# A change to a kernel

A Trainium2 kernel in Tile. Each change is traced through the code before it is run; then its result is given, and at the end why.

## The inputs

From the reference program:

~~~python
D_MODEL = 1024
BATCH = 1
SEQ = 1024
DEPTH = 2
MEM_TOKENS = 256
N_MIXERS = 2
MIX_WIDTH = 2 * D_MODEL
XATTN_WIDTH = MIX_WIDTH // 4
TOKEN_WIDTH = MIX_WIDTH - XATTN_WIDTH
XATTN_HEADS = 4
XATTN_HEAD_DIM = XATTN_WIDTH // XATTN_HEADS
S5_GROUP = 16
S5_STATE = 64
S5_GROUPS = TOKEN_WIDTH // S5_GROUP
GDN_HEAD_DIM = 128
GDN_V_HEADS = TOKEN_WIDTH // GDN_HEAD_DIM
GDN_QK_HEADS = GDN_V_HEADS // 2
GDN_QK_WIDTH = GDN_QK_HEADS * GDN_HEAD_DIM
CONV_WIDTH = 4
CHUNK = 64
NORM_EPS = 1e-6
S5_IN = 2 * TOKEN_WIDTH + 2 * XATTN_WIDTH
GDN_IN = 2 * GDN_QK_WIDTH + TOKEN_WIDTH + 2 * GDN_V_HEADS + TOKEN_WIDTH + 2 * XATTN_WIDTH
kernel_name = "hybrid_s5_gdn_xattn_trunk"
_first_inputs = setup_inputs
_narrow_inputs = setup_inputs
~~~

The reference program's inputs, by name, type and shape:

~~~text
x: float32 [1, 1024, 1024]
mem: float32 [1, 256, 1024]
norm_w: float32 [2, 1024]
w_out: float32 [2, 2048, 1024]
mem_norm_w: float32 [2, 1024]
w_mem_kv: float32 [2, 1024, 1024]
s5_w_in: float32 [1, 1024, 4096]
s5_lambda_re: float32 [1, 96, 64]
s5_lambda_im: float32 [1, 96, 64]
s5_log_step: float32 [1, 96]
s5_b_re: float32 [1, 96, 64, 16]
s5_b_im: float32 [1, 96, 64, 16]
s5_c_re: float32 [1, 96, 16, 64]
s5_c_im: float32 [1, 96, 16, 64]
s5_d: float32 [1, 1536]
s5_w_glu: float32 [1, 1536, 1536]
s5_b_glu: float32 [1, 1536]
gdn_w_in: float32 [1, 1024, 5656]
gdn_conv_w: float32 [1, 4, 3072]
gdn_a_log: float32 [1, 12]
gdn_dt_bias: float32 [1, 12]
gdn_norm_w: float32 [1, 128]
final_norm_w: float32 [1024]
~~~

## The kernel

This version passes the check below. Parts that the changes do not touch are left out, as marked.

~~~python
import math
from contextlib import ExitStack
from functools import partial
import concourse.bass as bass
import concourse.tile as tile
from concourse import mybir
from concourse._compat import with_exitstack
from concourse.masks import make_identity
F32 = mybir.dt.float32
F32R = mybir.dt.float32r
I32 = mybir.dt.int32
AF = mybir.ActivationFunctionType
ALU = mybir.AluOpType
MUL, ADD, SUB = ALU.mult, ALU.add, ALU.subtract
AX = mybir.AxisListType.X
PSUM = bass.MemoryType.PSUM
DRAM = bass.MemoryType.DRAM
MAGIC = 12582912.0
EPS = 1e-6
L = 1024
KD = 8
TAU = 8
NG = 96
class Kern:
    def __init__(self, tc, A, out):
        self.tc, self.nc, self.A, self.out = tc, tc.nc, A, out
        self.v, self.act, self.pe, self.pool = self.nc.vector, self.nc.scalar, self.nc.tensor, self.nc.gpsimd
        self.n = 0
    def tl(self, pool, shape, name, dt=F32, bufs=None):
        kw = {"bufs": bufs} if bufs else {}
        return pool.tile(list(shape), dt, name=name, tag=name, **kw)
    def once(self, pool, shape, name, dt=F32):
        self.n += 1
        return pool.tile(list(shape), dt, name=f"{name}_{self.n}", bufs=1)
    def dma(self, out, in_):
        self.nc.sync.dma_start(out=out, in_=in_)
    def tt(self, out, a, b, op, eng=None):
        (eng or self.v).tensor_tensor(out=out, in0=a, in1=b, op=op)
    def ts(self, out, a, s1, op0, s2=None, op1=None, eng=None):
        if op1 is None:
            (eng or self.v).tensor_scalar(out=out, in0=a, scalar1=s1, scalar2=None, op0=op0)
        else:
            (eng or self.v).tensor_scalar(out=out, in0=a, scalar1=s1, scalar2=s2, op0=op0, op1=op1)
    def stt(self, out, a, s, b, op0, op1):
        self.v.scalar_tensor_tensor(out=out, in0=a, scalar=s, in1=b, op0=op0, op1=op1)
    def split(self, src, hi, lo, eng=None):
        self.act.copy(hi, src)
        self.tt(lo, src, hi.bitcast(F32), SUB, eng)
# ... lines 49 to 56 left out
        for _ in range(3):
# ... lines 58 to 62 left out
    def mm3(self, ps, w, r, start, stop):
        (wh, wl), (rh, rl) = w, r
        mm = self.pe.matmul
        mm(ps, lhsT=wh, rhs=rh, start=start, stop=False)
        mm(ps, lhsT=wh, rhs=rl, start=False, stop=False)
        mm(ps, lhsT=wl, rhs=rh, start=False, stop=stop)
    def weight(self, src, cols=128, nk=8):
        raw = self.ring.tile([128, nk, cols], F32, name="wraw", tag="wraw")
        hi = self.ring.tile([128, nk, cols], F32R, name="whi", tag="whi")
        lo = self.ring.tile([128, nk, cols], F32R, name="wlo", tag="wlo")
        with self.tc.high_priority(offset=self.ahead):
            self.nc.scalar.dma_start(out=raw, in_=src)
            self.split(raw, hi, lo, self.wlo_eng)
        return hi, lo
    def project(self, pieces, rhs, n=512, m=128):
        at = (lambda c, k, s: rhs[k][c][:, s]) if isinstance(rhs, list) else (lambda c, k, s: rhs[c][:, k, s])
        toks = rhs[0][0].shape[1] if isinstance(rhs, list) else rhs[0].shape[2]
        nh = toks // n
        ps = [self.pp.tile([128, n], F32, name="pp", tag="pp") for _ in range(nh)]
        K = sum(p.shape[1] for p in pieces)
        k = 0
        for p in pieces:
            hi, lo = self.weight(p, cols=p.shape[2], nk=p.shape[1])
            for j in range(p.shape[1]):
                for h in range(nh):
                    s = slice(h * n, h * n + n)
                    self.mm3(ps[h][0:m], (hi[:, j], lo[:, j]), (at(0, k, s), at(1, k, s)),
                             k == 0, k == K - 1)
                k += 1
        return ps
    def constants(self, cp):
        v = self.v
        self.ident = self.once(cp, (128, 128), "ident")
        make_identity(self.nc, self.ident)
        self.ones = self.once(cp, (128, 128), "ones")
        v.memset(self.ones, 1.0)
        for nm, shape in (("nw", (128, 2, 8)), ("mnw", (128, 2, 8)), ("fnw", (128, 8)),
                          ("s5_d", (128, 12)), ("b_glu", (128, 12)), ("conv_w", (128, 24, 4)),
                          ("gnw", (128, 1))):
            t = self.once(cp, shape, nm)
            self.dma(t, self.A[nm])
            setattr(self, nm, t)
    def square_sum(self, wp, acc, x, first, bufs=2, eng=None):
        if first:
            self.act.activation(acc, x, AF.Square)
            return
        sq = self.tl(wp, x.shape, "sq", bufs=bufs)
        if eng is not None:
            self.tt(sq, x, x, MUL, eng)
        else:
            self.act.activation(sq, x, AF.Square)
        self.tt(acc, acc, sq, ADD)
    def rstd_cols(self, wp, acc, nch, name):
        nt = acc.shape[1] // 128
        ss = self.pa.tile([128, 512], F32, name="ps_a", tag="ps_a")
        for t in range(nt):
            self.pe.matmul(ss[:, t:t + 1], lhsT=acc[:, 128 * t:128 * t + 128], rhs=self.ones[:, 0:1],
                           start=True, stop=True)
        var = self.tl(wp, (128, nt), name + "v", bufs=1)
        self.ts(var, ss[:, 0:nt], 1.0 / nch, MUL, EPS, ADD)
        return self.rsqrt(wp, var, (128, nt), name)
    def on_partitions(self, wp, cols, name):
        out = []
        nt = cols.shape[1]
        for t0 in range(0, nt, 4):
            n = min(4, nt - t0)
            rb = self.pa.tile([128, 512], F32, name="ps_a", tag="ps_a")
            for t in range(n):
                dg = self.tl(wp, (128, 128), name + "dg", bufs=2)
                self.ts(dg, self.ident, cols[:, t0 + t:t0 + t + 1], MUL)
                self.pe.matmul(rb[:, 128 * t:128 * t + 128], lhsT=self.ones, rhs=dg, start=True, stop=True)
            out.append(rb[:, 0:128 * n])
        return out
    def rows_to(self, dst, halves):
        o = 0
        for r in halves:
            self.act.copy(dst[:, o:o + r.shape[1]], r)
            o += r.shape[1]
    def weighted(self, x, w, hi, lo):
        self.act.activation(hi, x, AF.Copy, scale=w)
        self.stt(lo, x, w, hi.bitcast(F32), MUL, SUB)
    def memory(self, wp):
        mt = self.once(wp, (128, 8, 256), "memT")
        acc = self.once(wp, (128, 256), "macc")
        for k in range(8):
            self.dma(mt[:, k], self.A["memT"][k])
            self.square_sum(wp, acc, mt[:, k], k == 0)
        mcol = self.rstd_cols(wp, acc, 1024, "mn")
        mrow = self.once(wp, (128, 256), "mrow")
        self.rows_to(mrow, self.on_partitions(wp, mcol, "mn"))
        for layer in range(2):
# ... lines 154 to 156 left out
            for ct in range(8):
                ps, = self.project([self.A["w_kv"][layer, ct]], (hh, hl), n=256)
                t = self.tl(wp, (128, 256), "kvt", bufs=2)
                self.tt(t, ps, mrow, MUL)
                if ct >= 4:
                    pt = self.pa.tile([128, 512], F32, name="ps_a", tag="ps_a")
# ... lines 163 to 166 left out
                self.dma(self.kvd[layer][ct], t)
    def scaled(self, out, ps, rb, fn=None):
        n = ps[0].shape[1]
        for i, p in enumerate(ps):
            s = slice(n * i, n * i + n)
            with self.tc.high_priority(offset=self.ahead):
                self.tt(out[:, s], p, rb[:, s], MUL)
        if fn is not None:
            self.act.activation(out, out, fn)
    def attention_inputs(self, h, wq, wg, rhs, wp):
        for w, dst, fn in ((wq, self.qx[h], None), (wg, self.gx[h], AF.Silu)):
            t = self.tl(wp, (128, L), "pj")
            self.scaled(t, self.project([w], rhs), rhs[2], fn)
            self.dma(dst, t)
    def attention(self, layer, h, half, ap, dst):
        scale = 128 ** -0.5
        hs = slice(512 * half, 512 * half + 512)
        kv = []
        for o in (0, 4):
            raw = self.tl(ap, (128, 256), f"kvr{o}")
            self.dma(raw, self.kvd[layer][o + h])
            kv.append([self.tl(ap, (128, 256), f"kv{o}{i}", F32R) for i in "hl"])
            self.split(raw, *kv[-1])
        (kh, kl), (vh, vl) = kv
        q, sg = self.tl(ap, (128, 512), "q"), self.tl(ap, (128, 512), "sg")
        self.dma(q, self.qx[h][:, hs])
        self.dma(sg, self.gx[h][:, hs])
        qh, ql = self.tl(ap, (128, 512), "qh", F32R), self.tl(ap, (128, 512), "ql", F32R)
        self.split(q, qh, ql)
        pr = self.tl(ap, (128, 4, 256), "pr")
        mx, sm = self.tl(ap, (128, 4), "mx"), self.tl(ap, (128, 4), "sm")
        for t2 in range(2):
            sc = self.pa.tile([128, 2, 256], F32, name="ps_a", tag="ps_a")
            for j in range(2):
                t = 2 * t2 + j
                s = slice(128 * t, 128 * t + 128)
                self.mm3(sc[:, j], (qh[:, s], ql[:, s]), (kh, kl), True, True)
            m = mx[:, 2 * t2:2 * t2 + 2]
            self.v.tensor_reduce(out=m, in_=sc, axis=AX, op=ALU.max)
            self.ts(m, m, -scale, MUL)
            for j in range(2):
                t = 2 * t2 + j
                self.act.activation(pr[:, t], sc[:, j], AF.Exp, bias=mx[:, t:t + 1], scale=scale,
                                    accum_out=sm[:, t:t + 1])
        self.v.reciprocal(out=sm, in_=sm)
        for t in range(4):
            self.ts(pr[:, t], pr[:, t], sm[:, t:t + 1], MUL)
        ph, pl = self.tl(ap, (128, 2, 512), "ph", F32R), self.tl(ap, (128, 2, 512), "pl", F32R)
        for b in range(2):
            pt = self.pa.tile([128, 512], F32, name="ps_a", tag="ps_a")
            for t in range(4):
                self.pe.transpose(pt[:, 128 * t:128 * t + 128], pr[:, t, 128 * b:128 * b + 128], self.ident)
            self.act.copy(ph[:, b], pt)
            self.tt(pl[:, b], pt, ph[:, b].bitcast(F32), SUB)
        po = self.pa.tile([128, 512], F32, name="ps_a", tag="ps_a")
        for b in range(2):
            d = slice(128 * b, 128 * b + 128)
            self.mm3(po, (vh[:, d], vl[:, d]), (ph[:, b], pl[:, b]), b == 0, b == 1)
        yx = self.tl(ap, (128, 512), "yx")
        self.tt(yx, po, sg, MUL)
        self.dma(dst[:, hs], yx)
    def s5_parameters(self, pool, tmp):
        nc, v, tt, ts, stt, A = self.nc, self.v, self.tt, self.ts, self.stt, self.A
        f = math.factorial
        def T(shape=(128, NG), dt=F32):
            return self.once(tmp, shape, "s5t", dt)
        def P(name, shape=(128, NG)):
            t = self.once(pool, shape, "s5" + name)
            setattr(self, "s5" + name, t)
            return t
# ... lines 237 to 308 left out
        BR, BI, CR, CI = P("BR", (128, NG, 8)), P("BI", (128, NG, 8)), P("CR", (128, NG, 9)), P("CI", (128, NG, 9))
# ... lines 310 to 353 left out
    def s5_groups(self, ct, wp):
        nc, v, act, pe, tt, ts = self.nc, self.v, self.act, self.pe, self.tt, self.ts
        pl = self.pool
        ud, yd = self.ud[ct], self.yd[ct]
        def T(name, shape, bufs=None):
            return self.tl(wp, shape, name, F32, bufs)
        def PA():
            return self.pa.tile([128, 4, 128], F32, name="ps_a", tag="ps_a")
        U = T("U", (128, 8, 128))
# ... lines 363 to 366 left out
        M = self.s5M[ct % 2]
# ... lines 368 to 371 left out
        for hf in range(2):
# ... lines 373 to 375 left out
        for t, src in ((y, yd), (u, ud)):
            self.dma(t.rearrange("c (t k) -> c t k", t=TAU), src.rearrange("t c k -> c t k"))
        self.stt(y, u, self.s5_d[:, ct:ct + 1], y, MUL, ADD)
        act.activation(y, y, AF.Gelu_apprx_tanh)
        self.dma(self.gy[ct], y)
    def s5_maps(self, ct, hf, wp, bcs8, ks):
        nc, v, act, pe, tt, ts = self.nc, self.v, self.act, self.pe, self.tt, self.ts
        pl = self.pool
        def T(name, shape, bufs=None):
            return self.tl(wp, shape, name, F32, bufs)
        def PA():
            return self.pa.tile([128, 4, 128], F32, name="ps_a", tag="ps_a")
        if True:
# ... lines 389 to 392 left out
            def bc(t):
                return t[:, ga:gb].unsqueeze(2).broadcast_to([128, 4, 16])
# ... lines 395 to 400 left out
            def pw(t, k):
                return t[:, ga:gb].unsqueeze(3).broadcast_to([128, 4, k, 16])
            def mt(t, k):
                return t.unsqueeze(2).broadcast_to([128, 4, k, 16])
# ... lines 405 to 424 left out
            def gf(t):
                return t[:, ga:gb].unsqueeze(2).broadcast_to([128, 4, 128])
# ... lines 427 to 434 left out
            SC = 6.283184
# ... lines 436 to 438 left out
    def s5_scan(self, ct, hf, wp, U, M, ys, ei, er, wb, wc):
        v, act, pe, tt = self.v, self.act, self.pe, self.tt
        ga = 8 * ct + 4 * hf
        def T(name, shape, bufs=None):
            return self.tl(wp, shape, name, F32, bufs)
        def PA():
            return self.pa.tile([128, 4, 128], F32, name="ps_a", tag="ps_a")
        if True:
# ... lines 447 to 463 left out
            S = T("vs", (128, 4, 128))
# ... lines 465 to 474 left out
    def hidden(self, hp):
        return (self.once(hp, (128, KD, L), "hh", F32R), self.once(hp, (128, KD, L), "hl", F32R),
                self.once(hp, (128, L), "hr"))
    def layer1(self):
        tc, A = self.tc, self.A
        P = partial(tc.tile_pool, reuse_waits="tile")
        with P(name="h1", bufs=1) as hp:
            h = self.hidden(hp)
            with P(name="s5p", bufs=1, side="right") as sp:
                with P(name="s5tmp", bufs=1, side="right") as tmp, P(name="mem", bufs=1, side="right") as mp:
                    with P(name="ld1", bufs=1, side="right") as wp:
                        acc = self.once(wp, (128, L), "acc")
                        for k in range(KD):
                            x = self.tl(wp, (128, L), "x", bufs=4)
                            self.dma(x, A["xT"][k])
                            self.weighted(x, self.nw[:, 0, k:k + 1], h[0][:, k], h[1][:, k])
                            self.square_sum(wp, acc, x, k == 0, eng=self.pool if k in (3, 5, 7) else None)
                        col = self.rstd_cols(wp, acc, 1024, "n1")
                        self.rows_to(h[2], self.on_partitions(wp, col, "n1"))
                        for i in range(2):
# ... lines 495 to 498 left out
                    self.s5_parameters(sp, tmp)
                with P(name="s5w", bufs=2, side="right") as wp:
                    for i in range(24):
                        if 2 <= i < 12:
                            self.s5_input(i, h, wp)
                        elif i >= 12:
                            t = self.tl(wp, (128, L), "pj")
                            self.scaled(t, self.project([A["s5_w_in"][i]], h), h[2], AF.Silu)
                            self.dma(self.gate[i - 12], t)
                        if i in self.s5_at:
                            self.s5_groups(self.s5_at.index(i), wp)
                    for hd in range(4):
                        self.attention_inputs(hd, A["s5_w_in"][24 + hd], A["s5_w_in"][28 + hd], h, wp)
        with P(name="y1", bufs=1) as yp, P(name="glu", bufs=2, side="right") as wp, \
                P(name="at1", bufs=1, side="right") as ap:
            yh, yl = self.once(yp, (128, 12, L), "yh", F32R), self.once(yp, (128, 12, L), "yl", F32R)
            for k in range(12):
                t = self.tl(wp, (128, L), "yr")
                self.nc.scalar.dma_start(out=t, in_=self.gy[k])
                self.split(t, yh[:, k], yl[:, k])
            for ct in range(12):
                w = A["w_glu"][ct]
                ps = self.project([w[:, 0:6], w[:, 6:12]], (yh, yl))
                y, g = self.tl(wp, (128, L), "ye"), self.tl(wp, (128, L), "ge")
                self.dma(y, self.gy[ct])
                self.dma(g, self.gate[ct])
                self.tt(y, y, g, MUL, self.pool)
                for j, p in enumerate(ps):
                    s = slice(512 * j, 512 * j + 512)
                    sg = self.tl(wp, (128, 512), "sig")
                    self.act.activation(sg, p, AF.Sigmoid, bias=self.b_glu[:, ct:ct + 1])
                    self.tt(y[:, s], y[:, s], sg, MUL)
                self.dma(self.yT[ct], y)
                if ct < 8:
                    self.attention(0, ct // 2, ct % 2, ap, self.yT[12 + ct // 2])
        st2 = ExitStack()
        hp = st2.enter_context(P(name="h2", bufs=1))
        h = self.hidden(hp)
        with P(name="yo", bufs=1, side="right") as yp, P(name="x1", bufs=1, side="right") as xp:
            acc = self.once(xp, (128, L), "acc")
            nat = lambda t: t.rearrange("p (k t) -> p t k", t=TAU)
            per = lambda t: t.rearrange("p (t k) -> p t k", t=4)
            for half in range(2):
                hs, ts_ = slice(512 * half, 512 * half + 512), slice(4 * half, 4 * half + 4)
                y = self.half_tiles(yp, 512, lambda i: 2 if i < 7 else 1)
                for i, k in enumerate([12, 13, 14, 15] + list(range(12))):
                    t = self.tl(xp, (128, 512), "yr", bufs=3)
                    self.nc.scalar.dma_start(out=t, in_=self.yT[k, :, hs])
                    self.split(t, y[i][0], y[i][1])
                for ct in range(KD):
                    w = A["w_out"][0, ct]
                    x = self.tl(xp, (128, 512), "xr", bufs=2)
                    self.dma(x, A["xT"][ct][:, hs])
                    p, = self.project([w[:, 0:8], w[:, 8:16]], y)
                    self.tt(x, p, x, ADD)
                    self.dma(self.x1[ct][:, hs], x)
                    hi, lo = (nat(t[:, ct])[:, ts_] for t in h[0:2])
                    w = self.nw[:, 1, ct:ct + 1]
                    self.act.activation(hi, per(x), AF.Copy, scale=w)
                    self.stt(lo, per(x), w, hi.bitcast(F32), MUL, SUB)
                    av = nat(acc)[:, ts_]
                    if ct == 0:
                        self.act.activation(av, per(x), AF.Square)
                    else:
                        sq = self.tl(xp, (128, 512), "sq", bufs=2)
                        self.act.activation(sq, x, AF.Square)
                        self.tt(av, av, per(sq), ADD)
            col = self.rstd_cols(xp, acc, 1024, "n2")
            self.rows_to(h[2], self.on_partitions(xp, col, "n2"))
        return st2, h
    def half_tiles(self, yp, n, bufs):
        return [[self.tl(yp, (128, n), f"o{c}{i}", F32R, bufs(i)) for c in "hl"] for i in range(16)]
    def s5_input(self, i, h, wp):
        t = self.tl(wp, (128, L), "pj")
        self.scaled(t, self.project([self.A["s5_w_in"][i]], h), h[2])
        self.dma(self.ud[i].rearrange("t c k -> c t k"), t.rearrange("c (t k) -> c t k", t=TAU))
    def gdn_scalars(self, sp, wp, h):
        v, act, pe, tt, ts, stt, A = self.v, self.act, self.pe, self.tt, self.ts, self.stt, self.A
        def P(name):
            t = self.once(sp, (128, 8, 12), "g" + name)
            setattr(self, "g" + name, t)
            return t
        def T():
            return self.once(wp, (128, 8, 12), "gt")
        ps = self.project([A["g_w_ab"]], h, m=24)
        ab = self.once(wp, (24, L), "ab")
        self.scaled(ab, [p[0:24] for p in ps], h[2][0:24])
        pt = self.pa.tile([128, 512], F32, name="ps_a", tag="ps_a")
# ... lines 587 to 592 left out
        def bc(t):
            return t.unsqueeze(1).broadcast_to([128, 8, 12])
# ... lines 595 to 609 left out
        tri, sel = self.once(wp, (128, 128), "tri"), self.once(wp, (128, 128), "sel")
        self.pool.affine_select(out=tri, in_=self.ones, pattern=[[1, 128]], compare_op=ALU.is_ge, fill=0.0,
                                base=0, channel_multiplier=-1)
        self.pool.affine_select(out=sel, in_=self.ones, pattern=[[0, 128]], compare_op=ALU.is_ge, fill=0.0,
                                base=-127, channel_multiplier=1)
        pg = self.pa.tile([128, 512], F32, name="ps_a", tag="ps_a")
        flat = lambda t: t.rearrange("p c h -> p (c h)")
        pe.matmul(pg[:, 0:96], lhsT=tri, rhs=flat(g), start=True, stop=True)
        G, eG, dl, eL = P("G"), P("eG"), P("dl"), P("eL")
        act.copy(flat(G), pg[:, 0:96])
        pl = self.pa.tile([128, 512], F32, name="ps_a", tag="ps_a")
# ... lines 621 to 626 left out
    def rows(self, wp, t, dst):
        pr = self.pa.tile([128, 512], F32, name="ps_a", tag="ps_a")
        self.pe.transpose(pr[0:96, 0:128], t.rearrange("p c h -> p (c h)"), self.ident)
        sb = self.once(wp, (96, 128), "rows")
        self.act.copy(sb, pr[0:96, 0:128])
        self.dma(dst, sb)
    def conv(self, ct, h, wp):
        ps = self.project([self.A["g_w_in"][ct]], h)
        x, o = self.tl(wp, (128, L + 3), "cx"), self.tl(wp, (128, L), "co")
        self.v.memset(x[:, 0:3], 0.0)
        self.scaled(x[:, 3:3 + L], ps, h[2])
        self.ts(o, x[:, 0:L], self.conv_w[:, ct, 0:1], MUL)
        for j in range(1, 4):
            self.stt(o, x[:, j:j + L], self.conv_w[:, ct, j:j + 1], o, MUL, ADD)
        self.act.activation(o, o, AF.Silu)
        self.dma(self.qkv[ct], o)
        return o
    def token_major(self, wp, ct, o):
        for c4 in range(2):
            pt = self.pa.tile([128, 4, 128], F32, name="ps_a", tag="ps_a")
# ... lines 647 to 657 left out
    def gdn_norms(self, sp, wp):
        tt, ts, act = self.tt, self.ts, self.act
# ... lines 660 to 665 left out
        rk2 = self.rk.unsqueeze(3).broadcast_to([128, 8, 6, 2])
        v4 = lambda t: t.rearrange("p c (h e) -> p c h e", e=2)
        br = self.once(wp, (128, 8, 12), "br")
        tt(v4(br), v4(self.gbe), rk2, MUL)
# ... lines 670 to 673 left out
    def g_tiles(self, gp):
        once, v = self.once, self.v
        self.negm = once(gp, (128, 128), "negm")
        v.memset(self.negm, 0.0)
        self.pool.affine_select(out=self.negm, in_=self.negm, pattern=[[1, 128]], compare_op=ALU.is_ge,
                                fill=-1e30, base=0, channel_multiplier=-1)
        self.Nb = [once(gp, (128, 6, 128), "N") for _ in range(2)]
        self.T64 = [once(gp, (64, 6, 64), "T64") for _ in range(2)]
        for t in self.Nb + self.T64:
            self.pool.memset(t, 0.0)
    def load_kq(self, c, hf, gp):
        cs = slice(128 * c, 128 * c + 128)
        kq = self.tl(gp, (128, 3, 2, 128), "kq")
        for i, t0 in ((0, 6), (1, 0)):
            self.dma(kq[:, :, i], self.qkvd[t0 + 3 * hf:t0 + 3 * hf + 3, :, cs].rearrange("t p k -> p t k"))
        return kq
    def g_scores(self, c, hf, gp):
        act, pe, tt, stt = self.act, self.pe, self.tt, self.stt
# ... lines 692 to 701 left out
        AT, MT = self.tl(gp, sh, "AT"), self.tl(gp, sh, "MT")
        for j in range(3):
            ps = self.pa.tile([128, 2, 128], F32, name="ps_a", tag="ps_a")
            pe.matmul(ps, lhsT=kq[:, j, 0], rhs=kq[:, j], start=True, stop=True)
            rk = self.rk[:, c, 3 * hf + j:3 * hf + j + 1]
            e2 = slice(2 * j, 2 * j + 2)
            for i, (o, e) in enumerate(((MT, Eb), (AT, E))):
                stt(o[:, e2], ps[:, i].unsqueeze(1).broadcast_to([128, 2, 128]), rk, e[:, e2], MUL, MUL)
        for b in range(4):
            s = slice(32 * b, 32 * b + 32)
            self.dma(self.Dm[c // 2][c % 2, b, 6 * hf:6 * hf + 6].rearrange("h j i -> j h i"), MT[s, :, s])
        self.dma(self.ATd[c, hf], AT)
        Lm = self.tl(gp, (128, 6, 96), "L", bufs=8)
        for h0, n in ((0, 4), (4, 2)):
            pt = self.pa.tile([128, 4, 128], F32, name="ps_a", tag="ps_a")
            for h in range(n):
                pe.transpose(pt[:, h], MT[:, h0 + h], self.ident)
            h1 = slice(h0, h0 + n)
            act.copy(Lm[32:64, h1, 0:32], pt[32:64, 0:n, 0:32])
            act.copy(Lm[64:128, h1], pt[64:128, 0:n, 0:96])
        return Lm
    def g_blocks(self, pair, gp):
        n = 96
        M, N = self.tl(gp, (n, 32, 32), "XM", bufs=1), self.tl(gp, (n, 32, 32), "XN", bufs=1)
        flat = "c b h j i -> (c b h) (j i)"
        self.dma(M.rearrange("p j i -> p (j i)"), self.Dm[pair].rearrange(flat))
        self.pool.memset(N, 0.0)
        self.v.memset(N.rearrange("p a b -> p (a b)")[:, 0:1024:33], 1.0)
        for m in range(31, 0, -1):
            w = 32 - m
            t = self.tl(gp, (n, 256), "XT", bufs=1)[:, 0:m * w].rearrange("p (j i) -> p j i", i=w)
            self.tt(t, M[:, 0:m, m:m + 1].broadcast_to([n, m, w]),
                    N[:, m:m + 1, m:32].broadcast_to([n, m, w]), MUL)
            self.tt(N[:, 0:m, m:32], N[:, 0:m, m:32], t, SUB)
        T = self.tl(gp, (n, 32, 32), "XM", bufs=1)
        self.act.copy(T, N.rearrange("p j i -> p i j"))
        for dst, src in ((self.Dn, N), (self.Dt, T)):
            self.dma(dst[pair].rearrange(flat), src.rearrange("p j i -> p (j i)"))
    def g_inverse(self, c, hf, gp, Lm):
        act, pe = self.act, self.pe
        N, T64 = self.Nb[hf], self.T64[hf]
        T22 = self.tl(gp, (128, 6, 32), "T22")
        h6 = slice(6 * hf, 6 * hf + 6)
        for b in range(4):
            s = slice(32 * b, 32 * b + 32)
            self.dma(N[s, :, s], self.Dn[c // 2][c % 2, b, h6].rearrange("h j i -> j h i"))
        for b in range(2):
            s = slice(32 * b, 32 * b + 32)
            self.dma(T64[s, :, s], self.Dt[c // 2][c % 2, b, h6].rearrange("h i j -> i h j"))
        self.dma(T22[64:96], self.Dt[c // 2][c % 2, 2, h6].rearrange("h i j -> i h j"))
        y = self.pa.tile([128, 6, 32], F32, name="ps_a", tag="ps_a")
        for h in range(6):
            for a, b in ((0, 32), (64, 96)):
                pe.matmul(y[a:a + 32, h], lhsT=Lm[b:b + 32, h, a:a + 32], rhs=N[b:b + 32, h, b:b + 32],
                          start=True, stop=True, tile_position=(b, a))
        Y1 = self.tl(gp, (128, 6, 32), "Y1")
        for a in (0, 64):
            act.copy(Y1[a:a + 32], y[a:a + 32])
        z = self.pa.tile([128, 6, 32], F32, name="ps_a", tag="ps_a")
        for h in range(6):
            pe.matmul(z[0:32, h], lhsT=T64[0:32, h, 0:32], rhs=Y1[0:32, h], start=True, stop=True,
                      tile_position=(0, 0))
            pe.matmul(z[32:64, h], lhsT=Y1[0:32, h], rhs=T64[0:32, h, 0:32], start=True, stop=True,
                      tile_position=(0, 32))
            pe.matmul(z[64:96, h], lhsT=T22[64:96, h], rhs=Y1[64:96, h], start=True, stop=True,
                      tile_position=(64, 64))
        act.mul(N[0:32, :, 32:64], z[0:32], -1.0)
        act.mul(N[64:96, :, 96:128], z[64:96], -1.0)
        act.mul(T64[32:64, :, 0:32], z[32:64], -1.0)
        y2 = self.pa.tile([128, 6, 64], F32, name="ps_a", tag="ps_a")
        for h in range(6):
            pe.matmul(y2[0:64, h], lhsT=Lm[64:128, h, 0:64], rhs=N[64:128, h, 64:128], start=True, stop=True,
                      tile_position=(64, 0))
        Y2 = self.tl(gp, (64, 6, 64), "Y2")
        act.copy(Y2, y2[0:64])
        z2 = self.pa.tile([128, 6, 64], F32, name="ps_a", tag="ps_a")
        for h in range(6):
            pe.matmul(z2[0:64, h], lhsT=T64[:, h], rhs=Y2[:, h], start=True, stop=True, tile_position=(0, 0))
        act.mul(N[0:64, :, 64:128], z2[0:64], -1.0)
        self.dma(self.Nd[c, hf], N)
    def gate_tile(self, g, h, wp):
        t = self.tl(wp, (128, L), "gg")
        self.scaled(t, self.project([self.A["g_w_in"][24 + g]], h), h[2], AF.Silu)
        self.dma(self.gate2[g], t)
    def g_step(self, c, hf, gp):
        act, pe, tt, ts, stt = self.act, self.pe, self.tt, self.ts, self.stt
        cs = slice(128 * c, 128 * c + 128)
        sh = (128, 6, 128)
        h6 = slice(6 * hf, 6 * hf + 6)
        S = self.S
        def two(n=(4, 2)):
            return [self.pa.tile([128, 4, 128], F32, name="ps_a", tag="ps_a") for _ in n]
        def parts(ps):
            return ((slice(0, 4), ps[0]), (slice(4, 6), ps[1][:, 0:2]))
        def col(t):
            return t[:, c, h6].unsqueeze(2).broadcast_to([128, 6, 128])
        kq = self.load_kq(c, hf, gp)
        AT, N, vT = (self.tl(gp, sh, nm) for nm in ("AT", "N", "vT"))
        kt = self.tl(gp, (128, 3, 128), "kt")
        self.dma(N, self.Nd[c, hf])
        self.dma(AT, self.ATd[c, hf])
        self.dma(vT, self.qkvd[12 + 6 * hf:18 + 6 * hf, :, cs].rearrange("t p k -> p t k"))
        self.dma(kt, self.kt[c, :, 3 * hf:3 * hf + 3, :])
        r = self.tl(gp, sh, "r")
        ps = two()
        for h in range(6):
            pe.transpose(ps[h // 4][:, h % 4], vT[:, h], self.ident)
        for s, p in parts(ps):
            tt(r[:, s], p, col(self.gbe)[:, s], MUL)
        ps = two()
        for j in range(3):
            h = 6 * hf + 2 * j
            pe.matmul(ps[j // 2][:, 2 * (j % 2):2 * (j % 2) + 2], lhsT=kq[:, j, 0], rhs=S[:, h:h + 2],
                      start=True, stop=True)
        for h in range(6):
            stt(r[:, h], ps[h // 4][:, h % 4], self.nbr[:, c, 6 * hf + h:6 * hf + h + 1], r[:, h], MUL, ADD)
        ps = two()
        for h in range(6):
            pe.matmul(ps[h // 4][:, h % 4], lhsT=N[:, h], rhs=r[:, h], start=True, stop=True)
        vn, vd = self.tl(gp, sh, "vn"), self.tl(gp, sh, "vd")
        for s, p in parts(ps):
            tt(vd[:, s], p, col(self.dlr)[:, s], MUL)
            act.copy(vn[:, s], p)
        ps = two()
        for j in range(3):
            h = 6 * hf + 2 * j
            pe.matmul(ps[j // 2][:, 2 * (j % 2):2 * (j % 2) + 2], lhsT=kq[:, j, 1], rhs=S[:, h:h + 2],
                      start=True, stop=True)
        o = self.tl(gp, sh, "o")
        for h in range(6):
            act.activation(o[:, h], ps[h // 4][:, h % 4], AF.Copy,
                           scale=self.geG[:, c, 6 * hf + h:6 * hf + h + 1])
        ps = two()
        for j in range(3):
            pe.matmul(ps[j // 2][:, 2 * (j % 2):2 * (j % 2) + 2], lhsT=kt[:, j], rhs=vd[:, 2 * j:2 * j + 2],
                      start=True, stop=True)
        for h in range(6):
            q = 6 * hf + h
            stt(S[:, q], S[:, q], self.geL[:, c, q:q + 1], ps[h // 4][:, h % 4], MUL, ADD)
        ps = two()
        for h in range(6):
            pe.matmul(ps[h // 4][:, h % 4], lhsT=AT[:, h], rhs=vn[:, h], start=True, stop=True)
        for s, p in parts(ps):
            tt(o[:, s], o[:, s], p, ADD)
        ss = self.tl(gp, (128, 6), "oss")
        for h in range(6):
            sq = self.tl(gp, (128, 128), "osq")
            act.activation(sq, o[:, h], AF.Square, accum_out=ss[:, h:h + 1])
        rq = self.rq[:, c, 3 * hf:3 * hf + 3].unsqueeze(2).broadcast_to([128, 3, 2])
        s2 = ss.rearrange("p (j e) -> p j e", e=2)
        tt(s2, s2, rq, MUL)
        tt(s2, s2, rq, MUL)
        ts(ss, ss, 1.0 / 128, MUL, EPS, ADD)
        y = self.rsqrt(gp, ss, (128, 6), "on")
        y2 = y.rearrange("p (j e) -> p j e", e=2)
        tt(y2, y2, rq, MUL)
        tt(o, o, y.unsqueeze(2).broadcast_to([128, 6, 128]), MUL)
        oT = self.tl(gp, sh, "oT")
        ps = two()
        for h in range(6):
            pe.transpose(ps[h // 4][:, h % 4], o[:, h], self.ident)
        for s, p in parts(ps):
            act.activation(oT[:, s], p, AF.Copy, scale=self.gnw)
        self.dma(self.oT[6 * hf:6 * hf + 6, :, cs].rearrange("t p k -> p t k"), oT)
    def out2(self, q, yp, wp):
        n = 256
        hs = slice(n * q, n * q + n)
        y = self.half_tiles(yp, n, lambda i: 2)
        for i, k in enumerate([12, 13, 14, 15] + list(range(12))):
            t = self.tl(wp, (128, n), "zr", bufs=2)
            if k >= 12:
                self.dma(t, self.yT2[k - 12, :, hs])
            else:
                g = self.tl(wp, (128, n), "zg", bufs=2)
                self.dma(t, self.oT[k, :, hs])
                self.dma(g, self.gate2[k][:, hs])
                self.tt(t, t, g, MUL, self.pool)
            self.split(t, y[i][0], y[i][1])
        xo = self.tl(yp, (128, 8, n), "xo", bufs=2)
        acc = self.tl(wp, (128, n), "facc", bufs=2)
        yield
        for ct in range(KD):
            w = self.A["w_out"][1, ct]
            x = self.tl(wp, (128, n), "xr", bufs=2)
            k = slice(n // TAU * q, n // TAU * (q + 1))
            self.dma(x.rearrange("p (t k) -> p t k", t=TAU),
                     self.x1[ct].rearrange("p (t k) -> p t k", t=TAU)[:, :, k])
            p, = self.project([w[:, 0:8], w[:, 8:16]], y, n=n)
            self.tt(xo[:, ct].rearrange("p (k t) -> p k t", t=TAU), x.rearrange("p (t k) -> p k t", t=TAU),
                    p.rearrange("p (k t) -> p k t", t=TAU), ADD)
            self.square_sum(wp, acc, xo[:, ct], ct == 0)
            yield
        col = self.rstd_cols(wp, acc, 1024, "fn")
        rb, = self.on_partitions(wp, col, "fn")
        for k in range(KD):
            self.stt(xo[:, k], xo[:, k], self.fnw[:, k:k + 1], rb, MUL, MUL)
            self.dma(self.out[k][:, hs], xo[:, k])
    def layer2(self, st, h):
        tc, A = self.tc, self.A
        P = partial(tc.tile_pool, reuse_waits="tile")
        gs = ExitStack()
        sp = gs.enter_context(P(name="gs", bufs=1, side="right"))
        self.ssq = self.once(sp, (128, 8, 12), "ssq")
        with P(name="gtmp", bufs=1, side="right") as wp:
            self.gdn_scalars(sp, wp, h)
        with P(name="cv", bufs=2, side="right") as wp:
            for ct in range(12):
                o = self.conv(ct, h, wp)
                self.token_major(wp, ct, o)
            with P(name="gn", bufs=1, side="right") as np_:
                self.gdn_norms(sp, np_)
            with P(name="g1", bufs=2, side="right") as gp:
                self.g_tiles(gp)
                units = [[(c, hf) for c in (2 * p, 2 * p + 1) for hf in range(2)] for p in range(4)]
                Lm = {}
                for p in range(5):
                    if p < 4:
                        Lm[p] = [self.g_scores(c, hf, gp) for c, hf in units[p]]
                    if p > 0:
                        self.g_blocks(p - 1, gp)
                    for ct in range(12 + 3 * p, 15 + 3 * p) if p < 4 else ():
                        self.conv(ct, h, wp)
                    if p > 0:
                        self.attention_inputs(p - 1, A["g_w_in"][35 + p], A["g_w_in"][39 + p], h, wp)
                        for (c, hf), l in zip(units[p - 1], Lm.pop(p - 1)):
                            self.g_inverse(c, hf, gp, l)
        gp = gs.enter_context(P(name="g2", bufs=2, side="right"))
        self.S = self.once(gp, (128, 12, 128), "S")
        self.v.memset(self.S, 0.0)
        with P(name="at2", bufs=1, side="right") as ap:
            for c in range(4):
                for hf in range(2):
                    self.g_step(c, hf, gp)
                for g in range(3 * c, 3 * c + 3):
                    self.gate_tile(g, h, ap)
                for half in range(2):
                    self.attention(1, c, half, ap, self.yT2[c])
        st.close()
        with P(name="o2", bufs=2) as yp, P(name="o2w", bufs=1) as wp:
            fill = self.chain(self.out2(q, yp, wp) for q in range(4))
            for c in range(4, 8):
                for hf in range(2):
                    self.g_step(c, hf, gp)
                for _ in range(5 if c < 7 else 3):
                    next(fill)
            for _ in fill:
                pass
        gs.close()
    @staticmethod
    def chain(gens):
        for g in gens:
            yield from g
    def build(self):
        tc = self.tc
        with ExitStack() as st:
            E = st.enter_context
            dr = E(tc.tile_pool(name="dram", bufs=1, space=DRAM))
            def D(name, n, shape=(128, L)):
                return [dr.tile(list(shape), F32, name=f"{name}{i}") for i in range(n)]
            self.ud, self.yd = D("ud", 12, (TAU, 128, 128)), D("yd", 12, (TAU, 128, 128))
            self.gy, self.gate = D("gy", 12), D("gate", 12)
            self.yT = dr.tile([16, 128, L], F32, name="yT")
            self.x1, self.gate2 = D("x1", 8), D("gate2", 12)
            self.yT2 = dr.tile([4, 128, L], F32, name="yT2")
            self.qkvd = dr.tile([24, 128, L], F32, name="qkv")
            self.qkv = [self.qkvd[i] for i in range(24)]
            self.kt = dr.tile([8, 128, 6, 128], F32, name="ktok")
            self.oT = dr.tile([12, 128, L], F32, name="oTd")
            self.kvd = [D(f"kv{i}", 8, (128, 256)) for i in range(2)]
            self.qx, self.gx = D("qx", 4), D("gx", 4)
            self.Grow, self.Brow = (dr.tile([96, 128], F32, name=n) for n in ("Grow", "Brow"))
            self.Dm, self.Dn, self.Dt = (D(n, 4, (2, 4, 12, 32, 32)) for n in ("Dm", "Dn", "Dt"))
            self.ATd, self.Nd = (dr.tile([8, 2, 128, 6, 128], F32, name=n) for n in ("ATd", "Nd"))
            cp = E(tc.tile_pool(name="const", bufs=1))
            self.ring = E(tc.tile_pool(name="ring", bufs=2))
            self.pp = E(tc.tile_pool(name="pp", bufs=4, space=PSUM))
            self.pa = E(tc.tile_pool(name="pa", bufs=4, space=PSUM))
            self.s5_at = [1, 2, 4, 5, 6, 8, 9, 10, 12, 13, 14, 16]
            self.wlo_eng, self.ahead = self.v, 600
            self.constants(cp)
            self.layer2(*self.layer1())
@with_exitstack
def tile_trunk(ctx, tc, A, out):
    Kern(tc, A, out).build()
def _layout(I):
    import numpy as np
    I = {k: np.asarray(v) for k, v in I.items()}
    def wt(w):
        k, n = w.shape
        return w.reshape(k // 128, 128, n // 128, 128).transpose(2, 1, 0, 3)
    def cols(a):
        return a.reshape(-1, 128).T
    w5, wg = I["s5_w_in"][0], I["gdn_w_in"][0]
    pm = np.arange(1536).reshape(12, 8, 16).transpose(0, 2, 1).reshape(-1)
    w5 = np.concatenate([w5[:, :1536][:, pm], w5[:, 1536:3072][:, pm], w5[:, 3072:]], 1)
    w_glu, b_glu, s5_d = I["s5_w_glu"][0][pm][:, pm], I["s5_b_glu"][0][pm], I["s5_d"][0][pm]
    w_out = [np.concatenate([I["w_out"][0][:1536][pm], I["w_out"][0][1536:]]), I["w_out"][1]]
    bt = [I[n][0].transpose(1, 0, 2) for n in ("s5_b_re", "s5_b_im")]
    ct = [I[n][0].transpose(2, 0, 1) for n in ("s5_c_re", "s5_c_im")]
    two = lambda p: np.concatenate(p, 0)
    out = {
        "xT": I["x"][0].reshape(128, 8, 1024).transpose(2, 1, 0).reshape(8, 128, 1024),
        "memT": I["mem"][0].T.reshape(8, 128, 256),
        "nw": np.stack([cols(a) for a in I["norm_w"]], 1),
        "mnw": np.stack([cols(a) for a in I["mem_norm_w"]], 1),
        "fnw": cols(I["final_norm_w"]),
        "w_kv": np.stack([wt(w) for w in I["w_mem_kv"]]),
        "w_out": np.stack([wt(w) for w in w_out]),
        "s5_w_in": wt(w5),
        "lam_re": two([I["s5_lambda_re"][0].T] * 2),
        "lam_im": two([I["s5_lambda_im"][0].T] * 2),
        "log_step": I["s5_log_step"],
        "s5_bc": np.stack([two(bt), two(bt[::-1]), two(ct), two(ct[::-1])], 1),
        "s5_d": cols(s5_d),
        "w_glu": wt(w_glu),
        "b_glu": cols(b_glu),
        "g_w_in": wt(np.concatenate([wg[:, :3072], wg[:, 3096:]], 1)),
        "g_w_ab": wg[:, 3072:3096].reshape(8, 128, 24).transpose(1, 0, 2),
# ... lines 1020 to 1026 left out
def _program(arrays):
    import numpy as np
    import concourse.bacc as bacc
    nc = bacc.Bacc("TRN2", target_bir_lowering=False, num_devices=1)
    A = {k: nc.dram_tensor(f"in_{k}_dram", a.shape, mybir.dt.from_np(a.dtype), kind="ExternalInput").ap()
         for k, a in arrays.items()}
    out = nc.dram_tensor("out_0_dram", (8, 128, 1024), F32, kind="ExternalOutput").ap()
    with tile.TileContext(nc) as tc:
        tile_trunk(tc, A, out)
    return nc
def kernel(**inputs):
    import numpy as np
    from concourse.bass_utils import run_bass_kernel_spmd as run
    arrays = _layout(inputs)
    nc = _program(arrays)
    r = run(nc, [{f"in_{k}_dram": a for k, a in arrays.items()}], core_ids=[0])
    got = r.results[0]["out_0_dram"]
    return np.ascontiguousarray(got.reshape(1024, 1024).T).reshape(1, 1024, 1024)
~~~

## The check

Each version is built for the chip and then run in the instruction-level simulator with its race detector on. The run must end, and the outputs must be finite and agree with the reference within bounds. A version can fail by a data race, a semaphore race, a deadlock, NaN or inf, wrong values, a read of memory that it has not written, or a refusal by the build. The simulator fills memory that was never written with NaN and refuses most reads of bytes that still belong to an earlier tile. Tile gives a tile its slot at its first write; tiles of one tag take their slots in the order in which the code first writes them, while other ready work may be reordered; a deadlock over slots is found when the kernel is built. The race detector takes semaphore waits and drains, with what follows from them, as order. Queue order serves between TensorE's matmuls and transposes, except in the row-tile case below; on another engine it does not order a compute instruction's write after an earlier compute instruction's read, whatever the distance. It also counts as data races, when nothing orders them, two engines on one PSUM bank and 32-partition quadrant, reads included; two matmuls from different row tiles of one tiling mode into one bank and quadrant; and two Pool instructions in which different Q7 cores both read or both write the same 16 partitions, the cores being counted from each operand's start partition. A wait on an engine's compute instruction covers its earlier compute instructions. Most reads of SBUF or PSUM bytes last written under another tensor's name are refused, padding included.

## Change 1, to the kernel above

~~~diff
--- before.py
+++ after.py
@@ -780,7 +780,7 @@
         act.mul(N[0:64, :, 64:128], z2[0:64], -1.0)
         self.dma(self.Nd[c, hf], N)
     def gate_tile(self, g, h, wp):
-        t = self.tl(wp, (128, L), "gg")
+        t = self.tl(wp, (128, L), "pj")
         self.scaled(t, self.project([self.A["g_w_in"][24 + g]], h), h[2], AF.Silu)
         self.dma(self.gate2[g], t)
     def g_step(self, c, hf, gp):
@@ -863,39 +863,44 @@
         for s, p in parts(ps):
             act.activation(oT[:, s], p, AF.Copy, scale=self.gnw)
         self.dma(self.oT[6 * hf:6 * hf + 6, :, cs].rearrange("t p k -> p t k"), oT)
-    def out2(self, q, yp, wp):
-        n = 256
-        hs = slice(n * q, n * q + n)
-        y = self.half_tiles(yp, n, lambda i: 2)
+    def out2_inputs(self, half, yp, wp):
+        hs = slice(512 * half, 512 * half + 512)
+        y = self.half_tiles(yp, 512, lambda i: 1)
         for i, k in enumerate([12, 13, 14, 15] + list(range(12))):
-            t = self.tl(wp, (128, n), "zr", bufs=2)
+            t = self.tl(wp, (128, 512), "zr", bufs=2)
             if k >= 12:
                 self.dma(t, self.yT2[k - 12, :, hs])
             else:
-                g = self.tl(wp, (128, n), "zg", bufs=2)
+                g = self.tl(wp, (128, 512), "zg", bufs=2)
                 self.dma(t, self.oT[k, :, hs])
                 self.dma(g, self.gate2[k][:, hs])
                 self.tt(t, t, g, MUL, self.pool)
             self.split(t, y[i][0], y[i][1])
-        xo = self.tl(yp, (128, 8, n), "xo", bufs=2)
-        acc = self.tl(wp, (128, n), "facc", bufs=2)
-        yield
+        return y
+    def out2(self, half, y, wp):
+        n = 512
+        hs = slice(n * half, n * half + n)
+        acc = self.tl(wp, (128, n), "facc")
+        xo = []
         for ct in range(KD):
             w = self.A["w_out"][1, ct]
             x = self.tl(wp, (128, n), "xr", bufs=2)
-            k = slice(n // TAU * q, n // TAU * (q + 1))
+            k = slice(n // TAU * half, n // TAU * (half + 1))
             self.dma(x.rearrange("p (t k) -> p t k", t=TAU),
                      self.x1[ct].rearrange("p (t k) -> p t k", t=TAU)[:, :, k])
-            p, = self.project([w[:, 0:8], w[:, 8:16]], y, n=n)
-            self.tt(xo[:, ct].rearrange("p (k t) -> p k t", t=TAU), x.rearrange("p (t k) -> p k t", t=TAU),
+            p, = self.project([w[:, 0:8], w[:, 8:16]], y)
+            xo.append(self.tl(wp, (128, n), f"xo{ct}"))
+            self.tt(xo[ct].rearrange("p (k t) -> p k t", t=TAU), x.rearrange("p (t k) -> p k t", t=TAU),
                     p.rearrange("p (k t) -> p k t", t=TAU), ADD)
-            self.square_sum(wp, acc, xo[:, ct], ct == 0)
-            yield
+            self.square_sum(wp, acc, xo[ct], ct == 0)
+            if ct < KD - 1:
+                yield
         col = self.rstd_cols(wp, acc, 1024, "fn")
         rb, = self.on_partitions(wp, col, "fn")
         for k in range(KD):
-            self.stt(xo[:, k], xo[:, k], self.fnw[:, k:k + 1], rb, MUL, MUL)
-            self.dma(self.out[k][:, hs], xo[:, k])
+            self.stt(xo[k], xo[k], self.fnw[:, k:k + 1], rb, MUL, MUL)
+            self.dma(self.out[k][:, hs], xo[k])
+        yield
     def layer2(self, st, h):
         tc, A = self.tc, self.A
         P = partial(tc.tile_pool, reuse_waits="tile")
@@ -923,29 +928,45 @@
                         self.conv(ct, h, wp)
                     if p > 0:
                         self.attention_inputs(p - 1, A["g_w_in"][35 + p], A["g_w_in"][39 + p], h, wp)
-                        for (c, hf), l in zip(units[p - 1], Lm.pop(p - 1)):
+                        for i, ((c, hf), l) in enumerate(zip(units[p - 1], Lm.pop(p - 1))):
+                            if p == 4:
+                                self.gate_tile(i, h, wp)
                             self.g_inverse(c, hf, gp, l)
-        gp = gs.enter_context(P(name="g2", bufs=2, side="right"))
+        g2 = ExitStack()
+        gp = g2.enter_context(P(name="g2", bufs=2, side="right"))
         self.S = self.once(gp, (128, 12, 128), "S")
         self.v.memset(self.S, 0.0)
+        steps = iter([(c, hf) for c in range(8) for hf in range(2)])
+        attn = iter([(hd, half) for hd in range(4) for half in range(2)])
         with P(name="at2", bufs=1, side="right") as ap:
-            for c in range(4):
-                for hf in range(2):
-                    self.g_step(c, hf, gp)
-                for g in range(3 * c, 3 * c + 3):
-                    self.gate_tile(g, h, ap)
-                for half in range(2):
-                    self.attention(1, c, half, ap, self.yT2[c])
-        st.close()
-        with P(name="o2", bufs=2) as yp, P(name="o2w", bufs=1) as wp:
-            fill = self.chain(self.out2(q, yp, wp) for q in range(4))
-            for c in range(4, 8):
-                for hf in range(2):
-                    self.g_step(c, hf, gp)
-                for _ in range(5 if c < 7 else 3):
-                    next(fill)
-            for _ in fill:
+            def attend():
+                hd, half = next(attn)
+                self.attention(1, hd, half, ap, self.yT2[hd])
+            for g in range(4, 12):
+                if g < 10:
+                    self.g_step(*next(steps), gp)
+                self.gate_tile(g, h, ap)
+                if g < 8:
+                    attend()
+            st.close()
+            o2 = ExitStack()
+            yp = o2.enter_context(P(name="o2y", bufs=1))
+            for i in range(4):
+                self.g_step(*next(steps), gp)
+                if i == 2:
+                    y = self.out2_inputs(0, yp, yp)
+                attend()
+        wp = o2.enter_context(P(name="o2w", bufs=1))
+        fill = self.out2(0, y, wp)
+        for s in steps:
+            self.g_step(*s, gp)
+            next(fill)
+        g2.close()
+        with P(name="o2z", bufs=1, side="right") as y2p:
+            y = self.out2_inputs(1, y2p, yp)
+            for _ in self.chain((fill, self.out2(1, y, wp))):
                 pass
+        o2.close()
         gs.close()
     @staticmethod
     def chain(gens):
~~~

### Trace

1. The diff, hunk by hunk.
 - `gate_tile`: tag "gg" becomes "pj", shape (128, 1024).
 - `out2` splits into `out2_inputs` (16 hi/lo pairs of 512 columns, tags "zr", "zg") and `out2` with n=512, eight tiles "xo0".."xo7", "facc", "xr", "sq" and a moved yield.
 - `layer2`, p == 4: four gate tiles, in pool "cv".
 - `layer2`, second part: pool "g2" gets its own stack; `steps` and `attn` iterators; new interleaving; pools "o2y", "o2w" on the left and "o2z" on the right. DRAM tensors concerned: `gate2`, `oT`, `yT2`, `x1`, `out`.

2. Do the gate tiles fit their pools? In "cv" (bufs=2) the tag "pj" already exists from `attention_inputs`, with shape (128, L). In "at2" it merely replaces "gg", one slot of 4 KiB. Each tile is written by `scaled`, read by the DMA into `gate2[g]`, then released. At p == 4, i runs 0..3, giving gates 0..3. Later g runs 4..11. All twelve are written once, and g=11 comes before `st.close()`, so `h` is alive for every projection.

3. The step iterator. `steps` has 16 pairs. The g loop takes six (g=4..9): (0,0) to (2,1). The i loop takes four: (3,0), (3,1), (4,0), (4,1). Six remain for `for s in steps`: (5,0) to (7,1). The state `S` is therefore updated in chunk order. `out2_inputs(0)` reads `self.oT[k, :, 0:512]`, that is chunks 0..3. At i=2 the steps through (4,0) have been written in the code, so chunks 0..3 are complete for both halves. `oT` closes for half 0. For half 1, chunks 4..7 are complete because the call follows the whole step loop.

4. `gate2[k][:, hs]` for k=0..11: all written before the i loop, by step 2. This read has a writer for every byte.

5. The attention iterator. `attn` holds (0,0), (0,1), (1,0), (1,1), (2,0), (2,1), (3,0), (3,1). `attend()` runs for g=4,5,6,7, which takes the first four. At i=0 it takes (2,0) and at i=1 it takes (2,1). At i=2 the order in the code is:
 `self.g_step(*next(steps), gp)`
 `if i == 2: y = self.out2_inputs(0, yp, yp)`
 `attend()`
 So six attentions precede `out2_inputs(0)`, and the seventh, (3,0), comes after it.

6. What does `out2_inputs(0)` read of `yT2`? Its list begins [12, 13, 14, 15], each through `self.dma(t, self.yT2[k - 12, :, hs])` with hs = 0:512.
 - k=12: head 0, written by (0,0), the first attend.
 - k=13: head 1, written by (1,0), the third.
 - k=14: head 2, written by (2,0), at i=0.
 - k=15: head 3, columns 0:512. The only writer is `attention(1, 3, 0, ap, self.yT2[3])`, whose last line is `self.dma(dst[:, hs], yx)`. That is the seventh attend, after this read.
 Could anything else have filled these bytes? `yT2` is a DRAM tile made in `build`, and its printed accesses are this read and the attention output. In layer 1 `attention` goes to `self.yT`, another tensor. No printed line writes head 3 earlier.

7. Could scheduling rescue the order? Dependencies follow program order of accesses. The read at k=15 has no earlier writer of its bytes to wait for, and the later write of (3,0) overlaps the read, so it becomes write after read and is held until the read finishes. The right value can therefore not arrive first on any schedule. The read gets DRAM that was never written, which the simulator fills with NaN.

8. Where would those bytes go? `self.split(t, y[3][0], y[3][1])` puts them into the operands for contraction index 3. In `out2(0, ...)` each of the eight ct projections contracts over y[3], so xo, the square sum and the first 512 columns of `out` would all be touched.

9. Does the build fail before that on space? Largest new moment: "o2y" beside "g2" and "at2". "o2y" holds 32 tiles of 2 KiB plus "zr" and "zg" at 4 KiB each: 72 KiB, against 68 KiB for the closed "h2" (32+32+4). "g2": kq, AT, N, vT, r, vn, vd, o, oT at 3 KiB, kt 1.5, osq 0.5, doubled, plus S 6: about 64 KiB. "at2": 6 for kv, 8 for q to ql, pr 4, ph and pl 8, yx 2, pj 4: 32 KiB. Ring 24, constants about 2. Sum about 194 KiB plus the "gs" tiles, partly left out, at most 384 bytes each and few. The Trainium skill (SBUF page) gives about 208 KiB usable, so growth of 4 KiB over the passing peak leaves room. "o2w" follows the closing of "at2": xo 16, xr 4, sq 4, facc 2, dg 1, about 27 KiB in its place. "o2z" takes 64 KiB where "g2" stood.

10. Pool nesting. On the right: gs, g2, at2; at2 closes, then g2, then o2z opens and closes, then gs. On the left: h2 closes, o2y opens, o2w opens, both close in `o2.close()`. Each side closes last-opened first.

11. The generator. `out2(0)` yields at ct=0..6 and once at the end, eight in all. Six `next(fill)` calls reach ct=5, and the chain resumes the rest and then half 1. In `project`, y[0][0].shape[1] is 512, so nh=1 and `p, =` unpacks one. `rstd_cols` gives four columns and `on_partitions` one rb tile, as `rb, =` expects. The x view is 8 by 64 at k = 0:64 or 64:128, matching 512 tokens.

12. Slot waits. For half 1, each xo tag has one slot, released by the output DMA of half 0, which is already in the code. The second set of y tiles lives in "o2z", so no slot cycle arises. The `pa` uses do not hold more tiles than before.

13. Weighing. Space, nesting, slots, gates and `oT` hold up on the printed lines. The missing writer for `yT2[3, :, 0:512]` does not depend on the schedule: it is read in `out2_inputs(0)` one `attend()` too early. The forecast is a failure by a read of memory never written. Its NaN would also spread to the outputs, but the read comes first.

Verdict before the run: it reads memory that it has not written, or goes out of bounds (chance of passing: 3 in 100).

### Result

The version produced NaN or inf.

~~~text
NonfiniteError: yT2_126 has 65536 nan elements, 100%
~~~

## Trying a fix

Steps 5 and 6 found this fault. The message's `yT2` carries 65536 NaN elements, which is 128 by 512: the whole k=15 read of head 3, half 0. The repair must place the seventh `attend()` before `out2_inputs(0, yp, yp)`, still within i == 2.

~~~diff
--- before.py
+++ after.py
@@ -954,7 +954,7 @@
             for i in range(4):
                 self.g_step(*next(steps), gp)
+                attend()
                 if i == 2:
                     y = self.out2_inputs(0, yp, yp)
-                attend()
         wp = o2.enter_context(P(name="o2w", bufs=1))
         fill = self.out2(0, y, wp)
~~~

Attention (3, 0) is now written before the half 0 load, so all four heads have a writer; (3, 1) follows at i == 3, before the half 1 load. The swap adds no tile and changes no pool. The remaining risk is what the NaN hid: the later values. Those seem sound on the printed lines. Chance of passing: 90 in 100.

The patched version passed the check.

The pass confirms that head 3, half 0 is written before the load and that the NaN hid no second fault that the check can see; the patched version was not run on a chip. The patch cures the fault and gives up only the load's place ahead of the seventh attention. "must place the seventh `attend()` before `out2_inputs(0, yp, yp)`, still within i == 2" is too strong: moving the load to i == 3, before that pass's `attend()`, would also put it after (3, 0).

## Why change 1 failed

The deciding rule, that a region must be written in program order before it is read, comes from the code and the check's NaN fill. Before the change, all eight attentions preceded `out2` in the code, which protected the load. A chip would take stale DRAM contents into the first 512 output columns (not run); the code's order settles that harm.

The trace in hindsight. The forecast of a failure and its cause were right; the run reported the unwritten bytes under NaN or inf, where the verdict named a read of memory not written. Steps 5 and 6 decided it, by running the iterator by hand up to i = 2 and naming the writer of each head; step 7 showed that scheduling cannot help. Step 9 is wrong to call its 4 KiB a growth "over the passing peak": it is growth over the same moment before the change, about 190 KiB. On the printed tiles the kernel above already reaches about 205 KiB at the end of layer 1 ("h2" 68, "yo" 92, "x1" 19, ring 24, constants 2), so the new moment stays below the passing peak. Step 9 left the "gs" tiles partly to unseen lines; the failing version reached the simulator, which settles the doubts on space and on slots at build, and the patched version passed with the same tiles and pools. Step 8's spread to `out` was not seen, since the message stops at `yT2`.

To carry over. When a consumer is moved up among producers drawn from an iterator, list the items drawn by that point and match them to the exact slices it reads. Here the place of one `attend()` call beside the load decided whether half 0 of all four heads existed.
